# A change to a kernel

A Trainium2 kernel in Tile. Each change is traced through the code before it is run; then its result is given, and at the end why.

## The inputs

From the reference program:

~~~python
D_MODEL = 1024
BATCH = 1
SEQ = 1024
DEPTH = 1
MEM_LEN = 256
MIX_WIDTH = D_MODEL // 2
N_BRANCH = 4
GDN_HEADS = 4
GDN_HEAD_DIM = MIX_WIDTH // GDN_HEADS
GDN_CHUNK = 64
GDN_CONV = 4
S5_GROUP = 16
S5_GROUPS = MIX_WIDTH // S5_GROUP
S5_STATE = 64
LRU_BLOCKS = 8
LRU_BLOCK = MIX_WIDTH // LRU_BLOCKS
LRU_CONV = 4
LRU_C = 8.0
SC_CONV = 3
XA_HEADS = 4
XA_HEAD_DIM = D_MODEL // XA_HEADS
D_FF = 128 * ((8 * D_MODEL // 3 + 127) // 128)
FFN_CONV = 3
EPS = 1e-6
IN_SIZES = (3 * MIX_WIDTH, MIX_WIDTH, 2 * GDN_HEADS, 2 * GDN_HEADS, MIX_WIDTH, MIX_WIDTH, MIX_WIDTH,
            MIX_WIDTH, MIX_WIDTH, MIX_WIDTH, N_BRANCH * D_MODEL)
IN_WIDTH = sum(IN_SIZES)
kernel_name = "hybrid_parallel_gated_bidir_encoder"
~~~

The reference program's inputs, by name, type and shape:

~~~text
x: float32 [1, 1024, 1024]
mem: float32 [1, 256, 1024]
mix_norm: float32 [1, 1024]
w_in: float32 [1, 1024, 9232]
gdn_conv: float32 [1, 4, 1536]
gdn_a_log: float32 [1, 2, 4]
gdn_dt_bias: float32 [1, 2, 4]
gdn_out_norm: float32 [1, 128]
s5_lambda_re: float32 [1, 2, 32, 64]
s5_lambda_im: float32 [1, 2, 32, 64]
s5_log_step: float32 [1, 2, 32]
s5_b_re: float32 [1, 2, 32, 64, 16]
s5_b_im: float32 [1, 2, 32, 64, 16]
s5_c_re: float32 [1, 2, 32, 16, 64]
s5_c_im: float32 [1, 2, 32, 16, 64]
s5_d: float32 [1, 512]
s5_glu_w: float32 [1, 512, 512]
s5_glu_b: float32 [1, 512]
lru_conv_w: float32 [1, 4, 512]
lru_conv_b: float32 [1, 512]
lru_gate_a_w: float32 [1, 2, 8, 64, 64]
lru_gate_a_b: float32 [1, 2, 512]
lru_gate_x_w: float32 [1, 2, 8, 64, 64]
lru_gate_x_b: float32 [1, 2, 512]
lru_lambda: float32 [1, 2, 512]
sc_conv: float32 [1, 3, 512]
w_branch: float32 [1, 4, 512, 1024]
w_mix_out: float32 [1, 1024, 1024]
xa_norm: float32 [1, 1024]
xa_mem_norm: float32 [1, 1024]
xa_w_q: float32 [1, 1024, 1024]
xa_w_kv: float32 [1, 1024, 2048]
xa_w_o: float32 [1, 1024, 1024]
ffn_norm: float32 [1, 1024]
ffn_w_up: float32 [1, 1024, 5632]
ffn_conv_w: float32 [1, 3, 5632]
ffn_conv_b: float32 [1, 5632]
ffn_w_down: float32 [1, 2816, 1024]
final_norm: float32 [1024]
~~~

## The kernel

This version passes the check below. Parts that the changes do not touch are left out, as marked.

~~~python
import math
from contextlib import ExitStack
from functools import partial
import numpy as np
import concourse.bass as bass
import concourse.tile as tile
from concourse import mybir
from concourse._compat import with_exitstack
F32 = mybir.dt.float32
F32R = mybir.dt.float32r
AF = mybir.ActivationFunctionType
ALU = mybir.AluOpType
AX = mybir.AxisListType
PSUM = bass.MemoryType.PSUM
DRAM = bass.MemoryType.DRAM
P = 128
S = 1024
D = 1024
KD = 8
NFF = 22
EPS = 1e-6
ADD, SUB, MUL, MAX, MIN = ALU.add, ALU.subtract, ALU.mult, ALU.max, ALU.min
# ... lines 23 to 56 left out
def _layout(i):
    f = lambda n: np.asarray(i[n])
    cols = lambda v: v.reshape(-1, P).T
    taps = lambda w: w.reshape(w.shape[0], -1, P).transpose(2, 1, 0).reshape(P, -1)
# ... lines 61 to 84 left out
    rows = lambda x: x.reshape(-1, 8, P).transpose(2, 1, 0)
# ... lines 86 to 96 left out
class _K:
    def __init__(self, ctx, tc, a):
        self.tc, self.nc, self.a = tc, tc.nc, a
        nc = self.nc
        pool = lambda **k: ctx.enter_context(tc.tile_pool(**k))
        self.const = pool(name="const", bufs=1)
        self.wp = pool(name="wp", bufs=3)
        self.dram = pool(name="dram", bufs=1, space=DRAM)
        self.pp = pool(name="pp", bufs=2, space=PSUM)
        self.sm = pool(name="sm", bufs=4, space=PSUM)
        self.vec = self.const.tile([P, NV], F32, name="vec")
        nc.sync.dma_start(self.vec, a["vec"])
        self.cst = {}
        self.ident = self.const.tile([P, P], F32, name="ident")
        nc.sync.dma_start(self.ident, a["cst"][:, 0:P])
        self.ones = self.const.tile([P, P], F32, name="ones")
        nc.vector.memset(self.ones, 1.0)
        self.mhalf = self.const.tile([P, 8], F32, name="mhalf")
        nc.scalar.activation(self.mhalf, self.ones[:, 0:8], AF.Copy, scale=-0.5)
        self.th = self.dram.tile([32, P, S], F32, name="thd")
        self.yd = self.dram.tile([4, 4, P, S], F32, name="yd")
        self.lo = "pool"
    def v(self, name, i=0, n=1):
        o = _OFF[name] + i
        return self.vec[:, o:o + n]
    def split(self, hi, lo, src, eng=None):
        self.nc.scalar.activation(hi, src, AF.Copy)
        e = self.nc.gpsimd if (eng or self.lo) == "pool" else self.nc.vector
        e.tensor_tensor(lo, src, hi.bitcast(F32), SUB)
    def weights(self, src, kt=8, pool=None):
        pool, step = pool or self.wp, 4
        def part(k, n):
            raw = pool.tile([P, step, P], F32, name="wr")[:, :n]
            wh = pool.tile([P, step, P], F32R, name="wh")[:, :n]
            wl = pool.tile([P, step, P], F32R, name="wl")[:, :n]
            self.nc.sync.dma_start(raw, src[:, k:k + n])
            self.split(wh, wl, raw)
            return wh, wl
        return [(lambda k=k: part(k, min(step, kt - k))) for k in range(0, kt, step)]
    def mm3(self, ps, parts, rh, rl, n=S):
        step = min(n, 512)
        nb = len(parts)
        k = -1
        for b, part in enumerate(parts):
            wh, wl = part()
            m = wh.shape[1]
            for i in range(m):
                k += 1
                for j, (w, r) in enumerate(((wh, rh), (wh, rl), (wl, rh))):
                    first, last = k == 0 and j == 0, b == nb - 1 and i == m - 1 and j == 2
                    for o in range(0, n, step):
                        self.nc.tensor.matmul(ps[:, o:o + step], w[:, i], r[:, k, o:o + step], start=first, stop=last)
                    if not last:
                        yield True
    def proj(self, src, rh, rl, kt=8):
        ps = self.pp.tile([P, S], F32, name="pp")
        yield from self.mm3(ps, self.weights(src, kt), rh, rl)
        return ps
    def run(self, gen):
        while True:
            try:
                next(gen)
            except StopIteration as e:
                return e.value
    def stt(self, out, in0, s, in1, op0, op1):
        self.nc.vector.scalar_tensor_tensor(out, in0, s, in1, op0, op1)
    def tt(self, out, a, b, op, eng=None):
        (eng or self.nc.vector).tensor_tensor(out, a, b, op)
    def ts(self, out, a, s1, s2, op0, op1=None, eng=None):
        e = eng or self.nc.vector
        if op1 is None:
            e.tensor_scalar(out, a, s1, None, op0)
        else:
            e.tensor_scalar(out, a, s1, s2, op0, op1)
    def conv(self, out, src, taps, left, bias=0.0):
        n = out.shape[-1]
        self.nc.scalar.activation(out, src, AF.Identity, bias=bias, scale=taps[:, left:left + 1])
        for j in range(taps.shape[-1]):
            s = j - left
            if s < 0:
# ... lines 177 to 196 stand in the diff
    def rstd(self, pool, ss, scale, eps):
        n = ss.shape[-1]
        r = pool.tile([P, 8], F32, name="rstd")[:, :n]
        self.ts(r, ss, scale, eps, MUL, ADD)
        self.nc.gpsimd.tensor_tensor(r, r, self.mhalf[:, :n], ALU.pow)
        return r
    def sumsq(self, pool, x, n, accs):
        if not accs:
            acc = pool.tile([P, S], F32, name="sqa", bufs=1)[:, :n]
            self.nc.scalar.activation(acc, x, AF.Square)
            accs.append(acc)
        else:
            sq = pool.tile([P, S], F32, name="hn")[:, :n]
            self.nc.scalar.activation(sq, x, AF.Square)
            self.tt(accs[0], accs[0], sq, ADD)
    def normed(self, pool, xs, acc, gain, hh, hl):
        r = self.rstd(pool, self.colsum(acc, 8), 1.0 / D, EPS)
        yield
        ps = self.rows(pool, r, 8)
        for k in range(KD):
            t = pool.tile([P, S], F32, name="hn")
            for i, p in enumerate(ps):
                c = slice(512 * i, 512 * i + 512)
# ... lines 220 to 234 stand in the diff
            self.nc.scalar.activation(out[:, 512 * i:512 * i + p.shape[-1]], p, AF.Copy)
        yield out
class Fill:
    def __init__(self):
        self.queue, self.mid = [], False
    def add(self, *gens):
        self.queue += gens
    def step(self):
        while self.queue:
            try:
                self.mid = next(self.queue[0])
                return True
            except StopIteration:
                self.queue.pop(0)
                self.mid = False
        return False
    def __call__(self, n):
        for _ in range(n):
            if not self.step():
                break
    def flush(self):
        while self.mid:
            self.step()
    def drain(self):
        while self.step():
            pass
class SPhase:
    def __init__(self, K, ctx, hh, hl, fill):
        self.K, self.nc, self.tc, self.fill = K, K.nc, K.tc, fill
        self.hh, self.hl = hh, hl
        self.pool = ctx.enter_context(K.tc.tile_pool(name="sp", bufs=1))
        self.ring = ctx.enter_context(K.tc.tile_pool(name="spr", bufs=1))
    def parts(self, *boxes):
        at = []
        def part(w):
            if not at or at[-1] + w > S:
                at.append(0)
                self.box = self.big(boxes[len(at) - 1])
            at[-1] += w
            return self.box[:, at[-1] - w:at[-1]]
        return part
    def big(self, n):
        return self.ring.tile([P, S], F32, name=n)
# ... lines 278 to 280 left out
        K, nc = self.K, self.nc
# ... lines 282 to 308 left out
        K, nc = self.K, self.nc
# ... lines 310 to 317 left out
        K, nc = self.K, self.nc
# ... lines 319 to 332 left out
                ps = K.pp.tile([P, S], F32, name="pp")
# ... lines 334 to 359 left out
        K, nc, tc = self.K, self.nc, self.tc
        G = 32
        part = self.parts("xc", "gl")
# ... lines 363 to 372 left out
        st, lr, th, mag = t(), t(), t(), t()
# ... lines 374 to 455 left out
        K, nc = self.K, self.nc
        ps = self.K.run(self.project(S5U + j))
# ... lines 458 to 463 left out
        K = self.K
# ... lines 465 to 477 left out
        K, nc, fill = self.K, self.nc, self.fill
        s5 = self.s5
        late = []
# ... lines 481 to 493 left out
                ps = K.sm.tile([P, 4, P], F32, name="sm")
# ... lines 495 to 500 left out
                pl = K.sm.tile([P, 512], F32, name="sm")[0:16, 0:480].rearrange("p (g n) -> p g n", g=2)
# ... lines 502 to 513 left out
                pv = K.sm.tile([P, 4, P], F32, name="sm")
# ... lines 515 to 527 left out
        K, nc = self.K, self.nc
        ps = K.sm.tile([P, 4, P], F32, name="sm")
        for g in range(4):
            nc.tensor.transpose(ps[:, g], tT[:, g], K.ident)
        tt = self.ring.tile([P, 4, P], F32, name="tt")
# ... lines 533 to 535 left out
        K, nc = self.K, self.nc
# ... lines 537 to 542 left out
        K = self.K
# ... lines 544 to 567 left out
    def s5_out(self, o):
        K, nc, H, s5 = self.K, self.nc, self.H, self.s5
# ... lines 570 to 576 left out
        tt = self.ring.tile([P, 4, P], F32, name="tT", bufs=2)
        nc.sync.dma_start(tt, self.tb[o])
        E = self.big("L").rearrange("p (i g c) -> p i g c", i=2, g=4)
# ... lines 580 to 585 left out
        ps = K.sm.tile([P, 4, P], F32, name="sm")
# ... lines 587 to 590 left out
        y = self.ring.tile([P, 4, P], F32, name="tt")
# ... lines 592 to 597 left out
        K, nc = self.K, self.nc
# ... lines 599 to 649 left out
    def __init__(self, K, ctx):
        self.K = K
        self.c = ctx.enter_context(K.tc.tile_pool(name="gs", bufs=1))
        self.t = lambda n, dt=F32: self.c.tile([P, 2, 4, 8], dt, name=f"g_{n}")
    def run(self, hh, hl, part):
        K, nc, t = self.K, self.K.nc, self.t
# ... lines 656 to 659 left out
        wh = self.c.tile([P, 8, 16], F32R, name="wbah")
        wl = self.c.tile([P, 8, 16], F32R, name="wbal")
        K.split(wh, wl, w, "dve")
        ps = K.pp.tile([P, S], F32, name="pp")[0:16]
        yield from K.mm3(ps, [lambda: (wh, wl)], hh, hl)
        row = part(S)[0:16]
        nc.scalar.activation(row, ps, AF.Copy)
        yield False
        pt = K.sm.tile([P, 512], F32, name="sm")[:, 0:P].rearrange("p (t c) -> p t c", c=16)
# ... lines 669 to 684 left out
        pg = K.sm.tile([P, 512], F32, name="sm")[:, 0:P].rearrange("p (a d n) -> p a d n", a=2, d=2)
# ... lines 686 to 689 left out
        dn = lambda x: x.rearrange("p d h t -> p d (h t)")
# ... lines 691 to 705 left out
class GPhase:
    def __init__(self, K, ctx, hh, hl, fill, sc):
        self.K, self.nc, self.tc, self.fill = K, K.nc, K.tc, fill
        self.hh, self.hl = hh, hl
# ... lines 710 to 728 left out
        self.idr, self.neg, self.one = cr[0], cr[1:3], cr[3]
# ... lines 730 to 734 left out
    def t3(self, n, pool=None, u=8, dt=F32):
        return (pool or self.p).tile([P, u, P], dt, name=n)
    def proj(self, blk):
        return self.K.proj(self.K.a["wi"][blk], self.hh, self.hl)
    def silu2(self, blk, ps, out=None):
        K, nc = self.K, self.nc
        c, th = self.w(0), self.w(1)
        K.conv(c, ps, K.v("gconv", 4 * blk, 4), 2)
        nc.scalar.activation(th, c, AF.Tanh, scale=0.5)
# ... lines 744 to 751 left out
        K = self.K
# ... lines 753 to 760 left out
        K, nc = self.K, self.nc
        x = x if len(x.shape) == 3 else x.rearrange("p (a b) -> p a b", a=8)
        for q in range(2):
            ps = K.sm.tile([P, 4, P], F32, name="sm")
# ... lines 765 to 769 left out
        K, nc = self.K, self.nc
        x = x.rearrange("p (a b) -> p a b", a=8)
        ss = self.r.tile([P, 8], F32, name="kss")
        pss = []
        for q in range(2):
            ps = K.sm.tile([P, 4, P], F32, name="sm")
# ... lines 776 to 786 left out
        K, nc = self.K, self.nc
        o = self.t3(name)
        for q in range(2):
            ps = K.sm.tile([P, 4, P], F32, name="sm")
# ... lines 791 to 794 left out
    def heads(self):
        K, nc, fill = self.K, self.nc, self.fill
        half = lambda gen, n: [next(gen) for _ in range(n)]
        self.diag(0)
        raw = K.run(self.proj(QKV + 4))
        self.decays(0)
        for h in range(4):
# ... lines 802 to 816 left out
            E, PT = self.E, self.t3("PT", u=16)
# ... lines 818 to 857 left out
        both = self.t3("Bn", u=16, dt=F32R)
        self.dg = [both[:, 0:8], both[:, 8:16], self.t3("G", dt=F32R), self.t3("dgl", dt=F32R)]
# ... lines 860 to 863 left out
    def decays(self, h):
        K, nc = self.K, self.nc
        E = self.E = self.t3("E", u=16)
        for d in range(2):
            for q in range(2):
                ps = K.sm.tile([P, 4, P], F32, name="sm")
# ... lines 870 to 880 left out
        K, nc, E = self.K, self.nc, self.E
        Bn = self.Bn = self.t3("Bn", u=16)
        for q in range(4):
            ps = K.sm.tile([P, 4, P], F32, name="sm")
# ... lines 885 to 888 left out
        K, nc, E = self.K, self.nc, self.E
        d4 = lambda x: x.rearrange("p (d u) c -> p d u c", d=2)
        sm = self.sm16
# ... lines 892 to 913 left out
        K, nc, fill = self.K, self.nc, self.fill
        E, Bn, hf, Y, sm = self.E, self.Bn, self.half, self.Y, self.sm16
# ... lines 916 to 920 left out
        p1 = K.sm.tile([P, 16, 32], F32, name="sm")[0:64]
# ... lines 922 to 934 left out
        p2 = K.sm.tile([P, 16, 32], F32, name="sm")[0:64]
# ... lines 936 to 943 left out
        prev = z
        fill(2)
        zt, t1 = sm("zt", 64), sm("t1", 64)
        lo, hi = slice(0, 64), slice(64, P)
        ps = [K.sm.tile([P, 8, 64], F32, name="sm") for d in range(2)]
# ... lines 949 to 963 left out
        ps = [K.sm.tile([P, 8, 64], F32, name="sm") for d in range(2)]
# ... lines 965 to 973 left out
        K, nc, fill = self.K, self.nc, self.fill
        o = self.o = self.t3("QK")
        St = [None, None]
        sm = lambda n, p=self.p: p.tile([P, P], F32, name=n)
# ... lines 978 to 980 left out
        for step in range(8):
            cs = (step, 7 - step)
            col = lambda x, d: x[:, d, h, cs[d]:cs[d] + 1]
            bank = lambda: K.sm.tile([P, 4, P], F32, name="sm")
# ... lines 985 to 1026 left out
        K, nc, o = self.K, self.nc, self.o
# ... lines 1028 to 1039 left out
    def finish(self, h):
        K, nc, o = self.K, self.nc, self.o
        fl = lambda x: x.rearrange("p a b -> p (a b)")
        sq = self.t3("w0")
        nc.scalar.activation(fl(sq), fl(o), AF.Square)
        ss = self.r.tile([P, 8], F32, name="oss")
        nc.vector.tensor_reduce(ss, sq, AX.X, ADD)
        r = self.power("or", ss, 1.0 / P, self.qs)
        K.tt(o, o, r.unsqueeze(2).to_broadcast([P, 8, P]), MUL)
    def finish_out(self, h):
        K, nc, o, zs = self.K, self.nc, self.o, self.zs
        for q in range(2):
            ps = K.sm.tile([P, 512], F32, name="sm")
# ... lines 1053 to 1058 left out
    ps = yield from K.proj(K.a["wi"][GT + i], hh, hl)
    t = pool.tile([P, S], F32, name="tho")
    K.nc.scalar.activation(t, ps, AF.Tanh, scale=0.5)
    K.nc.sync.dma_start(K.th[i], t)
    yield False
def branches(K, big):
    nc, tc = K.nc, K.tc
    mg = big.tile([P, 2, KD, S], F32R, name="big")
    with tc.tile_pool(name="bry", bufs=4) as ry, tc.tile_pool(name="brr", bufs=2) as r, \
            tc.tile_pool(name="br", bufs=1) as p:
        acc = p.tile([P, KD, S], F32, name="acc")
        for n, m in enumerate((1, 2, 3, 0)):
            y = r.tile([P, 2, 4, S], F32R, name="yhl")
            sc = 0.25 if m < 2 else 0.5
            for k in range(4):
                raw = ry.tile([P, S], F32, name="yraw")
# ... lines 1075 to 1090 left out
def mem_kv(K, norm):
    nc, tc, a = K.nc, K.tc, K.a
    M = 256
    K.kvd = K.dram.tile([16, P, M], F32, name="kvd")
    with tc.tile_pool(name="kv", bufs=1) as p, tc.tile_pool(name="kvr", bufs=2) as r, \
            tc.tile_pool(name="kvw", bufs=5) as w:
# ... lines 1097 to 1101 left out
        acc, row, late = [], None, []
        for k in range(KD):
            K.gained(r, x[:, k], k, "xamn", hm[:, 0], hm[:, 1], acc)
        rr = K.rrow(r, p, acc[0], M)
        steps = (1, 5, 8)
        for i in range(16):
            ps = K.sm.tile([P, 512], F32, name="sm")[:, :M]
            parts = K.weights(a["wkv"][i], pool=w) if i else [lambda x=x: x for x in ready]
            g = K.mm3(ps, parts, hm[:, 0], hm[:, 1], n=M)
            if i in (1, 2):
                for _ in range(18):
                    next(g)
                row = next(rr)
            if i in steps:
                next(norm)
            K.run(g)
            late.append((i, ps))
            while late and row is not None:
                j, ps = late.pop(0)
                t = r.tile([P, M], F32, name="kvt")
                K.tt(t, ps, row, MUL)
                nc.sync.dma_start(K.kvd[j], t)
def memory(K, p, kT, vt):
    nc = K.nc
    M = 256
    for i in range(KD):
        t = p.tile([P, M], F32, name="kvl", bufs=2)
        nc.sync.dma_start(t, K.kvd[8 + i])
        ps = K.sm.tile([P, 512], F32, name="sm")[:, :M].rearrange("p (b c) -> p b c", b=2)
        for b in range(2):
            nc.tensor.transpose(ps[:, b], t[:, b * P:b * P + P], K.ident)
        c = slice(i * P, i * P + P)
        nc.scalar.activation(vt[:, 0, :, c], ps, AF.Copy)
        K.tt(vt[:, 1, :, c], ps, vt[:, 0, :, c].bitcast(F32), SUB)
        t = p.tile([P, M], F32, name="kvl", bufs=2)
# ... lines 1137 to 1149 stand in the diff
            next(rr)
        ps = K.run(g)
        if i == 0:
            row = next(rr)
# ... lines 1154 to 1159 stand in the diff
    M = 256
    h, t = UNITS[n]
    c = slice(t * P, t * P + P)
    ps = K.sm.tile([P, 512], F32, name="sm")[:, :M]
    for k in range(2):
        d = 2 * h + k
        for i, (x, y) in enumerate(((0, 0), (0, 1), (1, 0))):
            nc.tensor.matmul(ps, qt[:, x, d, c], kT[:, y, d], start=k == 0 and i == 0, stop=k == 1 and i == 2)
    st = p.tile([P, 4], F32, name="st", bufs=4)
    nc.vector.reduce_max(st[:, 0:1], ps, axis=AX.X)
    K.ts(st[:, 1:2], st[:, 0:1], -0.0625, None, MUL)
    e = p.tile([P, M], F32, name="pe", bufs=4)
    nc.scalar.activation(e, ps, AF.Exp, bias=st[:, 1:2], scale=0.0625, accum_out=st[:, 2:3])
    nc.vector.reciprocal(st[:, 3:4], st[:, 2:3])
    K.ts(e, e, st[:, 3:4], None, MUL)
    return e
AHEAD = 3
def attend(K, p, pe, qt, ot, kT, vt, es):
    nc = K.nc
    M = 256
    def weigh(e, pt, t):
        pq = K.sm.tile([P, 512], F32, name="sm")[:, :M].rearrange("p (b c) -> p b c", b=2)
        for b in range(2):
            nc.tensor.transpose(pq[:, b], e[:, b * P:b * P + P], K.ident)
        c = slice(t % 4 * P, t % 4 * P + P)
        nc.scalar.activation(pt[:, 0, :, c], pq, AF.Copy)
        K.tt(pt[:, 1, :, c], pq, pt[:, 0, :, c].bitcast(F32), SUB)
    def values(h, q, pt):
        for k in range(2):
            d = 2 * h + k
            ps = K.pp.tile([P, S], F32, name="pp")[:, :512]
            v = vt[:, :, :, d * P:d * P + P]
# ... lines 1192 to 1200 stand in the diff
        if n < len(UNITS):
            es[n] = scores(K, pe, qt, kT, n)
        m = n - AHEAD
        h, t = UNITS[m]
        if t % 4 == 0:
            pt = p.tile([P, 2, 2, 512], F32R, name="pt", bufs=2)
        weigh(es.pop(m), pt, t)
        for v in list(pv):
            if next(v, 0) == 0:
                pv.remove(v)
        if t % 4 == 3:
            pv.append(values(h, t // 4, pt))
# ... lines 1213 to 1304 stand in the diff
    K = _K(ctx, tc, a)
    nc = tc.nc
    big = ctx.enter_context(tc.tile_pool(name="big", bufs=1))
    h = big.tile([P, 2, KD, S], F32R, name="big")
    hh, hl = h[:, 0], h[:, 1]
    with tc.tile_pool(name="xin", bufs=2) as xp:
        X = xp.tile([P, KD, S], F32, name="X", bufs=1)
        def norm():
            acc = []
            for k in range(KD):
                nc.sync.dma_start(X[:, k], a["x"][:, k])
                K.sumsq(xp, X[:, k], S, acc)
            yield
            yield from K.normed(xp, lambda k: X[:, k], acc[0], "mixn", hh, hl)
        mem_kv(K, norm())
    K.lo = "dve"
    fill = Fill()
    with tc.tile_pool(name="tho", bufs=1, side="right") as tp, ExitStack() as gs:
        gates = [gate_tile(K, tp, i, hh, hl) for i in range(32)]
        sc = Scalars(K, gs)
        with ExitStack() as c:
            s = SPhase(K, c, hh, hl, fill)
# ... lines 1327 to 1338 left out
            for go in sc.run(hh, hl, s.parts("xc", "gl", "cm0")):
                if not go:
                    fill(waits.pop(0))
            K.lo = "pool"
            for _ in scan:
# ... lines 1344 to 1348 left out
            fill(48)
            s.s5_glu()
            fill.drain()
        K.lo = "pool"
        fill.add(*gates[6:])
        with ExitStack() as c:
            g = GPhase(K, c, hh, hl, fill, sc)
            g.heads()
# ... lines 1357 to 1367 stand in the diff
                acc = []
                with tc.tile_pool(name="x1", bufs=1) as xp:
                    for j in range(KD):
# ... lines 1371 to 1395 stand in the diff
    arrays = _layout(inputs)
    nc = bacc.Bacc("TRN2", target_bir_lowering=False, num_devices=1)
    aps = {n: nc.dram_tensor(f"in_{n}", x.shape, mybir.dt.from_np(x.dtype), kind="ExternalInput").ap()
           for n, x in arrays.items()}
    out = nc.dram_tensor("out", (P, KD, S), F32, kind="ExternalOutput").ap()
    with tile.TileContext(nc, schedule_with_timeline_sim=True) as tc:
        tile_trunk(tc, aps, out)
    r = run_bass_kernel_spmd(nc, [{f"in_{n}": x for n, x in arrays.items()}], core_ids=[0])
    y = np.asarray(r.results[0]["out"])
    return np.ascontiguousarray(y.transpose(2, 1, 0).reshape(1, S, D))
~~~

## The check

Each version is built for the chip and then run in the instruction-level simulator with its race detector on. The run must end, and the outputs must be finite and agree with the reference within bounds. A version can fail by a data race, a semaphore race, a deadlock, NaN or inf, wrong values, a read of memory that it has not written, or a refusal by the build. The simulator fills memory that was never written with NaN and refuses most reads of bytes that still belong to an earlier tile. Tile gives a tile its slot at its first write; tiles of one tag take their slots in the order in which the code first writes them, while other ready work may be reordered; a deadlock over slots is found when the kernel is built.

## Change 1, to the kernel above

~~~diff
--- before.py
+++ after.py
@@ -177,20 +177,19 @@
                 self.stt(out[:, -s:], src[:, :n + s], taps[:, j:j + 1], out[:, -s:], MUL, ADD)
             elif s > 0:
                 self.stt(out[:, :n - s], src[:, s:], taps[:, j:j + 1], out[:, :n - s], MUL, ADD)
-    def rows(self, pool, col, nt, gp=False):
-        dg = pool.tile([P, 8, P], F32, name="dg", bufs=1)[:, :nt]
-        self.tt(dg, self.ident.unsqueeze(1).to_broadcast([P, nt, P]), col.unsqueeze(2).to_broadcast([P, nt, P]), MUL,
-                self.nc.gpsimd if gp else None)
+    def rows(self, pool, col, nt, name="dg", ps=None):
+        dg = pool.tile([P, max(nt, 4), P], F32, name=name, bufs=1)[:, :nt]
+        self.tt(dg, self.ident.unsqueeze(1).to_broadcast([P, nt, P]), col.unsqueeze(2).to_broadcast([P, nt, P]), MUL)
         f = dg.rearrange("p a b -> p (a b)")
         out = []
         for o in range(0, nt * P, 512):
             e = min(512, nt * P - o)
-            ps = self.sm.tile([P, 512], F32, name="sm")[:, :e]
-            self.nc.tensor.matmul(ps, self.ones, f[:, o:o + e], start=True, stop=True)
-            out.append(ps)
+            p = self.sm.tile([P, 512], F32, name="sm")[:, :e] if ps is None else ps[:, o:o + e]
+            self.nc.tensor.matmul(p, self.ones, f[:, o:o + e], start=True, stop=True)
+            out.append(p)
         return out
-    def colsum(self, acc, nt):
-        ss = self.sm.tile([P, 512], F32, name="sm")[:, :nt]
+    def colsum(self, acc, nt, ss=None):
+        ss = self.sm.tile([P, 512], F32, name="sm")[:, :nt] if ss is None else ss
         for t in range(nt):
             self.nc.tensor.matmul(ss[:, t:t + 1], acc[:, t * P:(t + 1) * P], self.ones[:, 0:1], start=True, stop=True)
         return ss
@@ -220,15 +219,16 @@
                 self.stt(t[:, c], xs(k)[:, c], self.v(gain, k), p, MUL, MUL)
             self.split(hh[:, k], hl[:, k], t, "dve")
         yield
-    def residual(self, pool, x, ps, j, gain, hh, hl, accs):
-        self.tt(x, x, ps, ADD)
-        self.gained(pool, x, j, gain, hh, hl, accs)
+    def scaled(self, x, j, gain, hi, lo):
+        self.nc.scalar.activation(hi, x, AF.Copy, scale=self.v(gain, j))
+        self.stt(lo, x, self.v(gain, j), hi.bitcast(F32), MUL, SUB)
     def gained(self, pool, x, j, gain, hh, hl, accs):
-        self.nc.scalar.activation(hh[:, j], x, AF.Copy, scale=self.v(gain, j))
-        self.stt(hl[:, j], x, self.v(gain, j), hh[:, j].bitcast(F32), MUL, SUB)
+        self.scaled(x, j, gain, hh[:, j], hl[:, j])
         self.sumsq(pool, x, x.shape[-1], accs)
-    def rrow(self, pool, keep, acc, n=S):
+    def rrow(self, pool, keep, acc, n=S, over=None):
         r = self.rstd(pool, self.colsum(acc, n // P), 1.0 / D, EPS)
+        if over is not None:
+            self.nc.vector.reciprocal(over, r)
         yield
         out = keep.tile([P, n], F32, name="rrow")
         for i, p in enumerate(self.rows(pool, r, n // P)):
@@ -1137,13 +1137,13 @@
         nc.sync.dma_start(t, K.kvd[i])
         K.split(kT[:, 0, i], kT[:, 1, i], t, "dve")
         yield
-def queries(K, xr, hx, qt, acc, ahead):
-    rr = K.rrow(xr, xr, acc)
+def queries(K, xr, hx, qt, acc, ahead, keep, rcol):
+    rr = K.rrow(xr, keep, acc, over=rcol)
     row = None
     for i in range(KD):
         if i == KD - 1:
             ahead()
-        g = K.proj(K.a["wq"][i], hx[:, 0], hx[:, 1])
+        g = K.proj(K.a["wq"][i], *hx.parts())
         if i == 0:
             for _ in range(14):
                 next(g)
@@ -1154,6 +1154,7 @@
         t = xr.tile([P, S], F32, name="hn")
         K.tt(t, ps, row, MUL)
         K.split(qt[:, 0, i], qt[:, 1, i], t, "dve")
+    return row
 UNITS = [(h, t) for h in range(4) for t in range(8)]
 def scores(K, p, qt, kT, n):
     nc = K.nc
@@ -1192,9 +1193,8 @@
             for n, _ in enumerate(K.mm3(ps, [lambda: (v[:, 0], v[:, 1])], pt[:, 0], pt[:, 1], 512)):
                 if n == 2:
                     yield
-            c = slice(512 * q, 512 * q + 512)
-            nc.scalar.activation(ot[:, 0, d, c], ps, AF.Copy)
-            K.tt(ot[:, 1, d, c], ps, ot[:, 0, d, c].bitcast(F32), SUB)
+            nc.scalar.activation(ot.at(0, d, q), ps, AF.Copy)
+            K.tt(ot.at(1, d, q), ps, ot.at(0, d, q).bitcast(F32), SUB)
             yield
     pv = []
     for n in range(AHEAD, len(UNITS) + AHEAD):
@@ -1213,92 +1213,412 @@
     for v in pv:
         for _ in v:
             pass
-def ffn(K, X, hf, acc, xr, out):
-    nc, tc, a = K.nc, K.tc, K.a
-    groups = [(4 * i, min(4, NFF - 4 * i)) for i in range((NFF + 3) // 4)]
-    with tc.tile_pool(name="ff", bufs=2) as r:
-        rr = K.rrow(xr, xr, acc)
-        row = []
-        def up(f0, n):
-            gs = []
-            for i in range(n):
-                f = f0 + i
-                c = [r.tile([P, S], F32, name=f"c{b}", bufs=1) for b in range(2)]
-                for b in range(2):
-                    fb = f + NFF * b
-                    g = K.proj(a["wup"][fb], hf[:, 0], hf[:, 1])
-                    if not row:
-                        for _ in range(14):
-                            next(g)
-                        next(rr)
-                    ps = K.run(g)
-                    if not row:
-                        row.append(next(rr))
-                    t = r.tile([P, S], F32, name="ut")
-                    K.tt(t, ps, row[0], MUL)
-                    K.conv(c[b], t, K.v("fconv", 3 * fb, 3), 1, K.v("fconvb", fb))
-                nc.scalar.activation(c[0], c[0], AF.Silu)
-                K.tt(c[0], c[0], c[1], MUL)
-                g = r.tile([P, 2, S], F32R, name="g", bufs=7)
-                K.split(g[:, 0], g[:, 1], c[0], "dve")
-                gs.append(g)
-            return gs
-        def down(f0, n, gs):
-            for j in range(KD):
-                wh, wl = K.weights(a["wdn"][j][:, f0:f0 + n], n)[0]()
-                ps = K.pp.tile([P, S], F32, name="pp")
-                for i, g in enumerate(gs):
-                    for q, (w, x) in enumerate(((wh, 0), (wh, 1), (wl, 0))):
-                        for o in (0, 512):
-                            nc.tensor.matmul(ps[:, o:o + 512], w[:, i], g[:, x, o:o + 512], start=i == 0 and q == 0,
-                                             stop=i == n - 1 and q == 2)
-                K.tt(X[:, j], X[:, j], ps, ADD)
-        def part(f0, n, gs, step, c, early):
-            acc = sq = None
-            for j in range(KD):
-                wh, wl = K.weights(a["wdn"][j][:, f0:f0 + n], n)[0]()
-                ps = K.pp.tile([P, S], F32, name="pp")[:, :512]
-                for i, g in enumerate(gs):
-                    for k, (w, x) in enumerate(((wh, 0), (wh, 1), (wl, 0))):
-                        nc.tensor.matmul(ps, w[:, i], g[:, x, c], start=i == 0 and k == 0, stop=i == n - 1 and k == 2)
-                K.tt(X[:, j, c], X[:, j, c], ps, ADD)
-                if j > 1:
-                    K.tt(acc, acc, sq, ADD)
-                sq = xr.tile([P, S], F32, name="hn")[:, :512] if j else xr.tile([P, S], F32, name="sqa")[:, :512]
-                nc.scalar.activation(sq, X[:, j, c], AF.Square)
-                acc = acc if j else sq
-                if j in step:
-                    yield
-            K.tt(acc, acc, sq, ADD)
-            yield
-            r = K.rstd(xr, K.colsum(acc, 4), 1.0 / D, EPS)
-            yield
-            row = K.rows(xr, r, 4, early)[0]
-            if early:
-                rs = xr.tile([P, S], F32, name="rrow")[:, :512]
-                nc.scalar.activation(rs, row, AF.Copy)
-                row = rs
-            for j in range(KD):
-                if early and j < 4:
-                    nc.scalar.activation(X[:, j, c], X[:, j, c], AF.Copy, scale=K.v("finn", j))
-                    nc.gpsimd.tensor_tensor(X[:, j, c], X[:, j, c], row, MUL)
+class Quarters:
+    class Part:
+        def __init__(self, q, x):
+            self.q, self.x = q, x
+        def __getitem__(self, i):
+            _, k, c = i
+            return self.q.at(self.x, k, c.start // 512)
+    def __init__(self, pool):
+        self.t = [quarter(pool, n) for n in range(4)]
+    def at(self, x, k, h):
+        return self.t[2 * h + k // 4][:, x, k % 4]
+    def parts(self):
+        return self.Part(self, 0), self.Part(self, 1)
+def quarter(pool, n, dt=F32R):
+    return pool.tile([P, 2, 4, 512], dt, name=f"bigq{n}")
+class Seven:
+    def __init__(self, K, raws, sets, src):
+        self.K, self.raws, self.sets, self.src = K, raws, sets, src
+        self.n = [0, 0]
+        self.a, self.x, self.w = {}, {}, {}
+    def raw(self, m=4):
+        self.n[0] += 1
+        pool = self.raws[self.n[0] % len(self.raws)]
+        return pool.tile([P, 4, P], F32, name="wr", bufs=self.raws.count(pool))[:, :m]
+    def fetch(self, key, src):
+        t = self.a[key] = self.raw(src.shape[1])
+        self.K.nc.sync.dma_start(t, src)
+    def load(self, f, i):
+        if f < len(self.src):
+            self.fetch((f, i), self.src[f][i in (1, 2)][:, 4 * (i > 1):4 * (i > 1) + 4])
+    def put(self, key, s):
+        m = s.shape[1]
+        self.n[1] += 1
+        pool = self.sets[self.n[1] % len(self.sets)]
+        n = self.sets.count(pool)
+        wh = pool.tile([P, 4, P], F32R, name="wh", bufs=n)[:, :m]
+        wl = pool.tile([P, 4, P], F32R, name="wl", bufs=n)[:, :m]
+        self.K.split(wh, wl, s, "pool")
+        self.w[key] = wh, wl
+    def part(self, g):
+        K = self.K
+        f, i = divmod(g, 7)
+        a11, a21, a22, a12 = [self.a.get((f, k)) for k in range(4)]
+        if i == 1:
+            s = self.x[1] = self.raw()
+            K.tt(s, a21, a22, ADD)
+        elif i == 2:
+            s = self.x[2] = self.raw()
+            K.tt(s, self.x[1], a11, SUB)
+        elif i == 4:
+            s = a21
+            K.tt(s, a11, a21, SUB)
+        elif i == 5:
+            s = self.x[2]
+            K.tt(s, a12, s, SUB)
+        else:
+            s = {0: a11, 3: a12, 6: a22}[i]
+        self.put(g, s)
+    def product(self, key, ps, x, start, stop=None):
+        wh, wl = self.w.pop(key)
+        m = wh.shape[1]
+        for i in range(m):
+            xh, xl = x[i]
+            for j, (a, b) in enumerate(((wh, xh), (wh, xl), (wl, xh))):
+                last = i == m - 1 and j == 2
+                self.K.nc.tensor.matmul(ps, a[:, i], b, start=start and i == 0 and j == 0,
+                                        stop=last and stop is not False,
+                                        skip_group_check=stop is None and not start)
+LO, HI = slice(0, 512), slice(512, S)
+class Tail:
+    LEAD = 3
+    def __init__(self, K, tc, big, bq, ot, keep, rrow, rcol, x1d, out):
+        self.K, self.nc, self.a, self.tc = K, K.nc, K.a, tc
+        self.bq, self.ot, self.keep, self.rcol, self.x1d, self.out = bq, ot, keep, rcol, x1d, out
+        self.x2d = K.dram.tile([KD, P, S], F32, name="x2d")
+        self.gd = K.dram.tile([NFF, P, S], F32, name="gd")
+        self.rxa = rrow
+        o = big.tile([P, 2, KD, S], F32R, name="big").rearrange("p a k s -> p (a k s)")
+        o = o.rearrange("p (n h c) -> p n h c", h=2, c=512)
+        self.four = [[(o[:, 4 * n + k, 0], o[:, 4 * n + k, 1]) for k in range(4)] for n in range(4)]
+        self.wo = [(h, j, b) for h in range(2) for j in ((0, 4, 1, 5, 2, 6, 3, 7) if h else range(8)) for b in range(2)]
+        self.dn = []
+        for q in range(2):
+            for j in range(0, KD, 2):
+                fs = range(0, NFF, 4)
+                last = q == 1 and j == KD - 2
+                self.dn += [(q, i, f) for i in (j, j + 1) for f in fs] if last else \
+                    [(q, i, f) for f in fs for i in (j, j + 1)]
+        self.R = len(self.wo)
+        self.D = self.R + 7 * NFF
+        self.fetched = 0
+    def prepare(self, s):
+        W = self.W
+        if s < self.R:
+            W.put(("o", s), W.a["o", s])
+        elif s < self.D:
+            W.part(s - self.R)
+        elif s < self.D + len(self.dn):
+            W.put(("d", s - self.D), W.a["d", s - self.D])
+    def fetch(self, s):
+        W, a = self.W, self.a
+        while self.fetched < min(s + 7, self.R):
+            h, j, b = self.wo[self.fetched]
+            W.fetch(("o", self.fetched), a["wo"][j][:, 4 * b:4 * b + 4])
+            self.fetched += 1
+        if s < self.R:
+            if s >= self.R - 5 and s < self.R - 1:
+                W.load(0, s - self.R + 5)
+        elif s < self.D:
+            f, i = divmod(s - self.R, 7)
+            if i > 1 and (f or i > 3):
+                W.load(f + 1, i - 2)
+            elif f == 0 and i == 3:
+                W.load(1, 0)
+                W.load(1, 1)
+        if s >= self.D - 7:
+            n = s - self.D + 7
+            if n < len(self.dn):
+                q, j, f = self.dn[n]
+                W.fetch(("d", n), a["wdn"][j][:, f:min(f + 4, NFF)])
+    def behind(self, s):
+        self.prepare(s + self.LEAD)
+        self.fetch(s)
+    def run(self):
+        K, nc, tc = self.K, self.nc, self.tc
+        with ExitStack() as right:
+            side = lambda st, name, n=1: st.enter_context(tc.tile_pool(name=name, bufs=n, side="right"))
+            self.fe = fe = side(right, "fe")
+            xs = ExitStack()
+            self.xr = xr = side(xs, "xr2")
+            self.W = W = Seven(K, [K.wp] * 3 + [fe] * 5, [K.wp] * 3 + [fe] * 2,
+                               [(self.a["wup"][f], self.a["wup"][f + NFF]) for f in range(NFF)])
+            with tc.manual_schedule(engines={mybir.EngineType.DVE, mybir.EngineType.Activation, mybir.EngineType.Pool}):
+                self.products()
+                xs_close = xs.close
+                self.rows(right, side, xs_close)
+                self.down()
+    def products(self):
+        K, nc = self.K, self.nc
+        f32 = lambda: K.sm.tile([P, 512], F32, name="sm")
+        self.Q, self.B12, self.B22, R = [f32() for _ in range(4)]
+        self.g32 = self.xr.tile([P, KD, 512], F32, name="g32")
+        self.acc = [None, None]
+        self.o2 = [None] * 4
+        self.X, self.ps = {}, {}
+        row = None
+        self.fetch(-1)
+        for s in range(self.LEAD):
+            self.prepare(s)
+        for s, (h, j, b) in enumerate(self.wo):
+            u = s // 2
+            if b == 0:
+                x = self.X[u] = self.xr.tile([P, 512], F32, name="X", bufs=3)
+                nc.sync.dma_start(x, self.x1d[j][:, 512 * h:512 * h + 512])
+                pp = K.pp.tile([P, S], F32, name="pp")
+                self.ps[u] = pp[:, :512]
+            x = [[self.ot.at(p, 4 * b + i, h) for p in range(2)] for i in range(4)]
+            self.W.product(("o", s), self.ps[u], x, b == 0, b == 1)
+            self.behind(s)
+            if s == 0:
+                nc.scalar.activation(R, self.rxa[:, LO], AF.Copy)
+            if b == 0 and u:
+                self.post(u - 1, R)
+            if s == 16:
+                nc.scalar.activation(R, self.rxa[:, HI], AF.Copy)
+                self.row = self.keep.tile([P, S], F32, name="rrow")
+            if s == 17:
+                row = self.factor(0, self.B22)
+                next(row)
+            if s == 18:
+                next(row)
+        self.spare = pp[:, 512:]
+        self.last = lambda: self.post(2 * KD - 1, R)
+    def factor(self, h, ps):
+        K = self.K
+        c = slice(4 * h, 4 * h + 4)
+        r = K.rstd(self.xr, K.colsum(self.acc[h], 4, ps[:, 0:4]), 1.0 / D, EPS)
+        K.tt(r, r, self.rcol[:, c], MUL)
+        yield
+        p = K.rows(self.xr, r, 4, ps=ps)[0]
+        K.nc.scalar.activation(self.row[:, 512 * h:512 * h + 512], p, AF.Copy)
+        yield
+    def part(self, to, x, eng="dve"):
+        self.K.split(to[0], to[1], x, eng)
+    def post(self, u, R):
+        K, nc = self.K, self.nc
+        h, j, _ = self.wo[2 * u]
+        x, k = self.X.pop(u), j % 4
+        g, q = self.g32, self.Q
+        K.tt(x, x, self.ps.pop(u), ADD)
+        b = self.B22 if j > 3 else self.B12
+        if h == 0 and j % 2:
+            b = self.B12 if j > 3 else self.B22
+        K.stt(b, x, K.v("ffnn", j), R, MUL, MUL)
+        first = self.acc[h] is None
+        if first:
+            self.acc[h] = self.xr.tile([P, 512], F32, name=f"sqa{h}")
+        if h == 0:
+            self.part(self.four[2 * (j > 3)][k], b)
+            nc.scalar.activation(g[:, j], b, AF.Copy)
+        elif j < 4:
+            K.tt(g[:, k], b, g[:, k], SUB)
+            self.part(self.four[1][k], g[:, k])
+        else:
+            if k == 0:
+                self.o2[:2] = [self.pairs(quarter(self.bq, n)) for n in range(2)]
+            t3 = self.B12
+            self.part(self.four[3][k], b)
+            K.tt(t3, b, t3, SUB)
+            K.tt(b, b, g[:, k], SUB)
+            self.part(self.o2[0][k], b)
+            self.part(self.o2[1][k], t3)
+            K.tt(g[:, k + 4], g[:, k + 4], b, SUB)
+        nc.scalar.activation(self.acc[h] if first else q, x, AF.Square)
+        if not first:
+            K.tt(self.acc[h], self.acc[h], q, ADD)
+        nc.sync.dma_start(self.x2d[j][:, 512 * h:512 * h + 512], x)
+    def pairs(self, t):
+        return [(t[:, 0, k], t[:, 1, k]) for k in range(4)]
+    def rows(self, right, side, close):
+        K, nc, W, o2 = self.K, self.nc, self.W, self.o2
+        fe = self.fe
+        bank = lambda: K.sm.tile([P, 512], F32, name="sm")
+        prev = fp = None
+        self.gs = {}
+        for f in range(NFF):
+            t = c = None
+            for i in range(7):
+                s = self.R + 7 * f + i
+                p = 7 * f + i
+                if i == 0:
+                    if f:
+                        A, B = bank(), bank()
+                    else:
+                        ab = K.pp.tile([P, S], F32, name="pp")
+                        A, B = ab[:, LO], ab[:, HI]
+                    x1 = self.four[0]
+                    W.product(p, A, x1, True)
+                    if f == 0:
+                        nc.tensor.matmul(B, W.w[1][0][:, 0], x1[0][0], start=True, stop=True)
+                        self.last()
+                        o2[2:] = [self.pairs(quarter(self.bq, n)) for n in (2, 3)]
+                    nc.scalar.activation(B, A, AF.Copy)
+                elif i == 1:
+                    C = bank() if f else self.spare
+                    W.product(p, C, self.four[1], True)
+                    p5 = fe.tile([P, 512], F32, name="p5")
+                    nc.scalar.activation(p5, C, AF.Copy)
+                elif i == 2:
+                    W.product(p, B, o2[0], False)
+                    u2 = fe.tile([P, 512], F32, name="u2")
+                    nc.scalar.activation(u2, B, AF.Copy)
+                    if f == 0:
+                        pr = bank()
+                        row = self.factor(1, pr)
+                        next(row)
+                elif i == 3:
+                    W.product(p, A, self.four[2], False)
+                    if f == 0:
+                        next(row)
+                        close()
+                        self.gp = side(right, "gp", 4)
+                        fp = self.fp = side(right, "ff")
+                        W.raws = W.raws + [fp] * 3
+                    t = [fp.tile([P, S], F32, name=f"ut{b}") for b in range(2)]
+                    K.tt(t[0][:, LO], A, self.row[:, LO], MUL)
+                elif i == 4:
+                    W.product(p, B, o2[1], False)
+                    K.tt(t[1][:, HI], B, p5, ADD)
+                elif i == 5:
+                    W.product(p, C, self.four[3], False)
+                    K.tt(t[0][:, HI], C, u2, ADD)
+                    K.tt(t[0][:, HI], t[0][:, HI], self.row[:, HI], MUL)
+                    c = [K.pp.tile([P, S], F32, name="pp")]
+                    self.middle(f, 0, t, c)
                 else:
-                    if early and j == 4:
-                        yield
-                    K.stt(X[:, j, c], X[:, j, c], K.v("finn", j), row, MUL, MUL)
-                nc.sync.dma_start(out[:, j, c], X[:, j, c])
-            yield
-        last = None
-        for f0, n in groups:
-            g = up(f0, n)
-            if last:
-                down(*last)
-            last = (f0, n, g)
-        f0, n, gs = last
-        one, two = [part(f0, n, gs, (1, 5) if q else (), slice(512 * q, 512 * q + 512), not q) for q in range(2)]
-        with tc.manual_schedule(engines={mybir.EngineType.DVE}):
-            for g in (one, two, one, two, one, two, two, one, two):
-                next(g)
+                    W.product(p, B, o2[2], False)
+                    K.tt(t[1][:, LO], B, self.row[:, LO], MUL)
+                    K.tt(t[1][:, HI], t[1][:, HI], self.row[:, HI], MUL)
+                    c.append(K.pp.tile([P, S], F32, name="pp"))
+                    self.middle(f, 1, t, c)
+                    prev = self.after(f, t, c)
+                if i < 6 and prev and next(prev, 1):
+                    prev = None
+                self.behind(s)
+                if f == 0 and i in (1, 2):
+                    for k in (2 * i - 2, 2 * i - 1):
+                        self.part(o2[2][k], self.g32[:, k + 4])
+                if f == NFF - 2 and i in (1, 2, 3, 4):
+                    if i == 1:
+                        self.ring = [x for o in (o2[3], self.four[0], self.four[1], o2[0], self.four[2], self.four[3])
+                                     for x in o]
+                    self.gated(0, i - 1)
+                if f == NFF - 1 and i > 1:
+                    self.gated(0, i + 2)
+        self.prev = prev
+    def middle(self, f, b, t, c):
+        K = self.K
+        n = f + NFF * b
+        K.nc.scalar.activation(c[b], t[b], AF.Identity, bias=K.v("fconvb", n), scale=K.v("fconv", 3 * n + 1))
+    def after(self, f, t, c):
+        K = self.K
+        def taps(b):
+            for k, (o, i) in enumerate(((slice(1, S), slice(0, S - 1)), (slice(0, S - 1), slice(1, S)))):
+                w = K.v("fconv", 3 * (f + NFF * b) + 2 * k)
+                K.stt(c[b][:, o], t[b][:, i], w, c[b][:, o], MUL, ADD)
+        taps(0)
+        s = self.fp.tile([P, S], F32, name="sg", bufs=2)
+        K.nc.scalar.activation(s, c[0], AF.Silu)
+        yield
+        taps(1)
+        yield
+        K.tt(s, s, c[1], MUL)
+        K.nc.sync.dma_start(self.gd[f], s)
+        yield
+    def gated(self, q, f):
+        r = self.gp.tile([P, 512], F32, name="gr")
+        self.nc.sync.dma_start(r, self.gd[f, :, 512 * q:512 * q + 512])
+        g = self.gs[q, f] = self.ring[(NFF * q + f) % len(self.ring)]
+        self.part(g, r)
+    def down(self):
+        K, nc, W = self.K, self.nc, self.W
+        self.Xq = [quarter(self.bq, n, F32).rearrange("p a k c -> p (a k) c") for n in (1, 2)]
+        free = len(self.ring) - NFF
+        after = {0: (9, 10, 11), 1: (12, 13), 2: (14, 15), 3: (16, 17), 4: (18, 19), 5: (20,), 7: (21,)}
+        bank = lambda: K.sm.tile([P, 512], F32, name="sm")
+        ps, late, end = {}, [], None
+        self.sq = [None, None]
+        for n, (q, j, f) in enumerate(self.dn):
+            if (q, j) not in ps:
+                ps[q, j] = bank()
+                x = self.Xq[q][:, j]
+                nc.sync.dma_start(x, self.x2d[j, :, 512 * q:512 * q + 512])
+            m = min(4, NFF - f)
+            W.product(("d", n), ps[q, j], [self.gs[q, f + i] for i in range(m)], f == 0, f + m == NFF)
+            self.behind(self.D + n)
+            if self.prev and next(self.prev, 1):
+                self.prev = None
+            for g in after.get(n, ()):
+                self.gated(0, g)
+            if late and n % 2 == 0:
+                for x in late:
+                    self.total(*x)
+                late = []
+            if q == 0 and j == KD - 1:
+                lead = range(free + f, free + f + m)
+                for g in ([*range(free)] if f == 0 else []) + [*lead]:
+                    if g < NFF:
+                        self.gated(1, g)
+            if q == 1 and j == 1 and f in (4, 12):
+                next(end)
+            if f + m == NFF:
+                late.append((q, j, ps[q, j]))
+                if q == 0 and j == KD - 1:
+                    end = self.finish(0)
+        for x in late:
+            self.total(*x)
+        self.finish(1)
+    def total(self, q, j, ps):
+        K, nc = self.K, self.nc
+        x = self.Xq[q][:, j]
+        K.tt(x, x, ps, ADD)
+        if j == 0:
+            self.sq[q] = self.fp.tile([P, S], F32, name=f"ut{q}")
+        acc = self.sq[q]
+        last = q == 1 and j == KD - 1
+        if j == 0:
+            nc.scalar.activation(acc[:, :512], x, AF.Square)
+        elif last:
+            nc.scalar.activation(acc[:, 512:], x, AF.Square)
+        else:
+            if j % 2:
+                self.pq = K.pp.tile([P, S], F32, name="pp")
+            sq = self.pq[:, :512] if j % 2 else self.pq[:, 512:]
+            nc.scalar.activation(sq, x, AF.Square)
+            K.tt(acc[:, :512], acc[:, :512], sq, ADD)
+        if q == 1 and j < 3:
+            nc.scalar.activation(x, x, AF.Copy, scale=K.v("finn", j))
+    def finish(self, q):
+        g = self.final(q)
+        if q == 0:
+            return g
+        for _ in g:
+            pass
+    def final(self, q):
+        K, nc = self.K, self.nc
+        pp = K.pp.tile([P, S], F32, name="pp")
+        ss = pp[:, 0:4]
+        for x in range(1 + q):
+            for t in range(4):
+                c = 512 * x + t * P
+                nc.tensor.matmul(ss[:, t:t + 1], self.sq[q][:, c:c + P], K.ones[:, 0:1], start=x == 0, stop=True,
+                                 skip_group_check=x == 1)
+        r = K.rstd(self.fe, ss, 1.0 / D, EPS)
+        yield
+        row = K.rows(self.fe, r, 4, ps=pp[:, 512:])[0]
+        X = self.Xq[q]
+        rs = self.fe.tile([P, 512], F32, name="u2")
+        nc.scalar.activation(rs, row, AF.Copy)
+        for j in ((3, 4, 0, 5, 1, 6, 2, 7) if q else range(KD)):
+            if q and j < 3:
+                K.tt(X[:, j], X[:, j], rs, MUL, nc.gpsimd)
+            else:
+                K.stt(X[:, j], X[:, j], K.v("finn", j), row if q else rs, MUL, MUL)
+            nc.sync.dma_start(self.out[:, j, 512 * q:512 * q + 512], X[:, j])
+        yield
 @with_exitstack
 def tile_trunk(ctx, tc, a, out):
     ctx.enter_context(tc.manual_schedule(engines={mybir.EngineType.PE}))
@@ -1357,11 +1677,13 @@
             fill.drain()
     mg = branches(K, big)
     x1d = K.dram.tile([KD, P, S], F32, name="x1d")
-    right = ExitStack()
-    with tc.tile_pool(name="bq", bufs=1) as bq:
+    bs = ExitStack()
+    with tc.tile_pool(name="keep", bufs=1, side="right") as keep:
+        bq = bs.enter_context(tc.tile_pool(name="bq", bufs=1))
+        rcol = keep.tile([P, 8], F32, name="rcol")
         with tc.tile_pool(name="at", bufs=1) as at:
             with tc.tile_pool(name="xr", bufs=1) as xr:
-                hx = bq.tile([P, 2, KD, S], F32R, name="bigq")
+                hx = Quarters(bq)
                 kT = at.tile([P, 2, KD, 256], F32R, name="kT")
                 vt = at.tile([P, 2, 2, D], F32R, name="vt")
                 mem = memory(K, at, kT, vt)
@@ -1371,25 +1693,20 @@
                         x = xp.tile([P, S], F32, name="X")
                         nc.sync.dma_start(x, a["x"][:, j])
                         ps = K.run(K.proj(a["wmo"][j], mg[:, 0], mg[:, 1]))
-                        K.residual(xr, x, ps, j, "xan", hx[:, 0], hx[:, 1], acc)
+                        K.tt(x, x, ps, ADD)
+                        for h in range(2):
+                            K.scaled(x[:, 512 * h:512 * h + 512], j, "xan", hx.at(0, j, h), hx.at(1, j, h))
+                        K.sumsq(xr, x, S, acc)
                         nc.sync.dma_start(x1d[j], x)
                         next(mem)
                 qt = big.tile([P, 2, KD, S], F32R, name="big")
                 es = {}
-                queries(K, xr, hx, qt, acc[0], lambda: es.update({n: scores(K, at, qt, kT, n) for n in range(AHEAD)}))
+                rrow = queries(K, xr, hx, qt, acc[0],
+                               lambda: es.update({n: scores(K, at, qt, kT, n) for n in range(AHEAD)}), keep, rcol)
             with tc.tile_pool(name="att", bufs=1) as p:
-                ot = bq.tile([P, 2, KD, S], F32R, name="bigq")
+                ot = Quarters(bq)
                 attend(K, p, at, qt, ot, kT, vt, es)
-        xr = right.enter_context(tc.tile_pool(name="xr2", bufs=1, side="right"))
-        X = xr.tile([P, KD, S], F32, name="X")
-        hf = big.tile([P, 2, KD, S], F32R, name="big")
-        acc = []
-        for j in range(KD):
-            nc.sync.dma_start(X[:, j], x1d[j])
-            ps = K.run(K.proj(a["wo"][j], ot[:, 0], ot[:, 1]))
-            K.residual(xr, X[:, j], ps, j, "ffnn", hf[:, 0], hf[:, 1], acc)
-    ffn(K, X, hf, acc[0], xr, out)
-    right.close()
+        Tail(K, tc, big, bq, ot, keep, rrow, rcol, x1d, out).run()
 def kernel(**inputs):
     import concourse.bacc as bacc
     from concourse.bass_utils import run_bass_kernel_spmd
~~~

### Trace

1. The hunks, in order.
- `rows`, `colsum`: accept a caller's PSUM slice `ps`/`ss`; `dg` becomes `[P, max(nt,4), P]`.
- `residual` goes, `scaled` comes; `rrow` gains `over`, a reciprocal of `r`.
- `queries`: `rrow` lives in `keep`, reads `hx.parts()`, returns `row`.
- `attend.values`: writes `ot.at(x, d, q)`.
- `ffn` is replaced by `Quarters` (tags `bigq0..3`), `Seven` (tags `wr`, `wh`, `wl`) and `Tail` (pools `fe`, `xr2`, `gp`, `ff`; PSUM tags `sm`, `pp`; DRAM `x2d`, `gd`).
- `tile_trunk`: pool `keep` on the right, `bq` entered through `bs`, call of `Tail.run`.

2. `Quarters`. `at(x,k,h)` is `t[2*h + k//4][:, x, k%4]`, 512 wide. `mm3` asks for `r[:, k, o:o+512]` with o = 0, 512, so h = 0, 1. For k=5, o=512 that is `t[3][:, x, 1]`, which `K.scaled(..., hx.at(0,5,1), hx.at(1,5,1))` wrote. `values` covers d = 0..7, q = 0, 1, so all of `ot` is written before `products` reads it.

3. `rcol` and `rxa`. `queries` advances `rr` twice at i=0. The reciprocal into `rcol` comes before the first `yield`, and `row` is written after it. `self.row` takes tag `rrow` (bufs=1) at s=16, but its first write is in `factor(0)` at s=18, after the copy `R <- rxa[:, HI]`, the last read of `rxa`. The slot is free by then.

4. Weight prefetch. R = 32, D = 32 + 154 = 186. `fetch(-1)` loads `o` 0..5, and `prepare(0..2)` uses 0..2. `W.load(0, 0..3)` runs at s = 27..30. `part(0)` at s=29 needs a11 (s=27). `part(1)` at s=30 needs a21 and a22 (s=28, 29). `part(3)` at s=32 needs a12 (s=30). `W.w[1]` exists for the f=0 dummy matmul because `part(1)` ran at s=30. For f=1 the loads fall at i = 3, 3, 4, 5 of f=0, and `part(7)` runs at s=36 (i=4), after a11 arrived at i=3. The index `i-2 = 4` at i=6 loads a key nobody reads, with in-range slice `[:, 4:8]`.

5. PSUM slots. `Q, B12, B22, R` hold all four `sm` slots, so f=0 takes `ab` from `pp`. One `pp` slot holds `ps[15]` with `spare`; the other held `ps[14]`, released by `post(14)` at s=30. `pr = bank()` at i=2 follows `self.last()`, which ends `Q` and `R`. `c[0]` at i=5 reuses the `spare` tile after `K.tt(t[0][:, HI], C, u2, ADD)`. `c[1]` at i=6 reuses `ab` after the last read of B. No cycle appears on these trips.

6. Operands in `post`. `B12`, `B22`, `R`, `Q` come from `K.sm`, which is PSUM. `K.stt(b, x, K.v(...), R, MUL, MUL)` has one PSUM tensor input, R. `self.part(..., b)` defaults to "dve", so GpSimd stays off PSUM. For h=1 the order of j is 0, 4, 1, 5, ... At u=8 (j=0) `b = self.B12`. At u=9 (j=4) `b = self.B22` and `t3 = self.B12`, and the line is `K.tt(t3, b, t3, SUB)`.

Is that legal on VectorE? Both inputs, `B22` and `B12`, are PSUM tiles. The Trainium skill, "PSUM — Partial Sum Buffer", states that a VectorE instruction may take at most one tensor input from PSUM, and that the chip reads a second one as zeros without an error. Neither input here is a pointer scalar, and no line copies `B12` to SBUF first. The instruction is traced four times (u = 9, 11, 13, 15). It is an operand pair that the hardware rules do not allow. Were it let through with the chip's behaviour, `o2[1]` would hold `b` instead of `b - t3`, and product i=4 would be wrong.

7. The other new VectorE instructions. `K.tt(b, b, g[:, k], SUB)` has one PSUM input. `K.tt(t[1][:, HI], B, p5, ADD)` and `K.tt(t[0][:, HI], C, u2, ADD)` take SBUF copies as second input. `taps` reads `t[b]` from SBUF and `c[b]` from PSUM. The GpSimd multiply in `final` uses `rs`, an SBUF tile. Only the line of step 6 has two PSUM inputs.

8. Seeded accumulation. `nc.scalar.activation(B, A, AF.Copy)` seeds B, then `W.product(p, B, o2[0], False)` must add. ScalarE writes leave the written-bits alone, so B needs them set by an earlier matmul. At f=0 the 512-column dummy matmul sets them. The next `sm` tiles are first written in the order `pr` (at f=0), then A, B, C at f=1. If slots rotate in order, B lands on `B22`'s bank, fully written by `rows` in `factor(0)`. If it lands on `B12`'s bank, the last matmuls there were 256-column scores or transposes, and part of the seed is overwritten. This is a possible fault that depends on slot choice.

9. The ring. It has 24 entries. `gated(0, 0..3)` at f=20 fills `o2[3]`, which no product of `rows` reads. At f=21, g=4 (i=2) overwrites `four[0][0]`, last read at i=0; g=8 (i=6) overwrites `four[1][0]`, last read at i=1. `Xq` takes `bigq1` and `bigq2`, last read at i=4 and i=6 of f=21. `gd[21]` is written when `prev` reaches its third step at n=1 of `down`, and read at n=7. All reads follow their writes.

10. `final(1)`. `ss = pp[:, 0:4]` lies in one bank on all 128 partitions. At x=0 the matmuls t = 0..3 each have `start=True`. The Trainium skill, "PSUM — Partial Sum Buffer", states that such a matmul clears the bits of the whole bank on its quadrants and then sets only its own columns. After t=3 only column 3 is set. At x=1, `start=False`: columns 0, 1, 2 are overwritten with the j=7 squares from `acc[:, 512:]`, and only column 3 adds. Tokens 512..895 get a norm from 128 of 1024 features, so their outputs are about √8 too large. `skip_group_check` only silences a check. This is a finite error on every schedule, met at the very end of the run.

11. Space and pools, in KiB per partition: `big` 64, `bq` 64, `wp` 18, `keep` 4, `fe` 10+8+2+2+2 = 24, `gp` 8, `ff` 6+8+8 = 22, sum 204, plus `ident` and `ones` 1, small tiles and `vec`. `NV` is left out, so the byte total against about 208 cannot be formed. `bs` is never closed, so `bq` is still open when `big` closes; the Trainium skill does not say what follows from that. Both points could only add a refusal at build.

12. Ranking. The two-PSUM-input `tensor_tensor` of step 6 stands in the program on every schedule and is met first, when the kernel is built for the chip. The tight space and the open pool point the same way. If the build accepts all of it, step 10 makes the values wrong for certain, with step 8 as a further possibility. The forecast is a refusal by the build, with wrong values as the second outcome.

Verdict before the run: the build refuses it (chance of passing: 3 in 100).

### Result

The version was refused by the build.

~~~text
AssertionError: tensor_tensor: in0 and in1 cannot both be in PSUM; an instruction reads at most one non-scalar input from PSUM (copy one to SBUF first)
  line 1349, in run: self.products()
  line 1378, in products: self.post(u - 1, R)
  line 1424, in post: K.tt(t3, b, t3, SUB)
  line 164, in tt: (eng or self.nc.vector).tensor_tensor(out, a, b, op)
~~~

## Trying a fix

Step 6 found it: `tt` at line 164 refuses `in0`=`b` and `in1`=`t3` from line 1424. One operand must come from SBUF; the split in `four[3][k]` already supplies it without new space. Steps 10, 8 and 11 name the matmul order, seed and unclosed pool mended too.

~~~diff
--- before.py
+++ after.py
@@ -1422,5 +1422,7 @@
             t3 = self.B12
             self.part(self.four[3][k], b)
-            K.tt(t3, b, t3, SUB)
+            hi, lo = self.four[3][k]
+            K.tt(t3, hi.bitcast(F32), t3, SUB)
+            K.tt(t3, t3, lo.bitcast(F32), ADD)
             K.tt(b, b, g[:, k], SUB)
             self.part(self.o2[0][k], b)
@@ -1452,6 +1454,7 @@
                     x1 = self.four[0]
                     W.product(p, A, x1, True)
+                    if f < 2:
+                        nc.tensor.matmul(B, W.w[p + 1][0][:, 0], x1[0][0], start=True, stop=True)
                     if f == 0:
-                        nc.tensor.matmul(B, W.w[1][0][:, 0], x1[0][0], start=True, stop=True)
                         self.last()
                         o2[2:] = [self.pairs(quarter(self.bq, n)) for n in (2, 3)]
@@ -1602,9 +1605,8 @@
         pp = K.pp.tile([P, S], F32, name="pp")
         ss = pp[:, 0:4]
-        for x in range(1 + q):
-            for t in range(4):
+        for t in range(4):
+            for x in range(1 + q):
                 c = 512 * x + t * P
-                nc.tensor.matmul(ss[:, t:t + 1], self.sq[q][:, c:c + P], K.ones[:, 0:1], start=x == 0, stop=True,
-                                 skip_group_check=x == 1)
+                nc.tensor.matmul(ss[:, t:t + 1], self.sq[q][:, c:c + P], K.ones[:, 0:1], start=x == 0, stop=x == q)
         r = K.rstd(self.fe, ss, 1.0 / D, EPS)
         yield
@@ -1708,4 +1710,5 @@
                 attend(K, p, at, qt, ot, kT, vt, es)
         Tail(K, tc, big, bq, ot, keep, rrow, rcol, x1d, out).run()
+        bs.close()
 def kernel(**inputs):
     import concourse.bacc as bacc
~~~

Each subtraction now has one PSUM input; `hi` and `lo` together carry `b` up to the rounding of `lo`. Each column of `final` finishes its sum before the next start, and the seed of f=1 finds its bits set whichever slot it gets. No tile is added. What remains is what the assertion hid: roughly 205 KiB plus the unprinted `vec`, and slot order across the engines scheduled by hand. A pass is more likely than not. Chance of passing: 66 in 100.

The patched version passed the check.

The run confirms that the patched version builds and agrees with the reference; it was not run on a chip. The patch cures the fault: each of the two VectorE instructions that now form `t3` has one PSUM input. It adds the rounding of `lo` to `t3`, one VectorE instruction for each of the four `j` concerned, and a dummy matmul at f=1; in `final` the four `x=0` sums no longer all come before the `x=1` sums. Subtracting both parts of `four[0][k]` from `b` after `K.tt(b, b, g[:, k], SUB)` would give the same difference up to rounding; that was not run. The hunks for steps 8, 10 and 11 were not tested alone.

## Why change 1 failed

The rule that decides the case is a limit of VectorE: at most one tensor input from PSUM. The Trainium skill, "PSUM — Partial Sum Buffer", states it, and the builder asserts it while tracing. Before the change the residual `X` and the squares lay in SBUF, so each such instruction met at most one PSUM operand. The change keeps the scaled blocks of the feed-forward input in the PSUM tiles `B12` and `B22`, and `K.tt(t3, b, t3, SUB)` reads both.

On a chip. The build refuses this version, so no program exists and nothing reaches a chip.

The trace in hindsight. Step 6 decided it, with the right line and rule. Step 9 is false in placing the write of `gd[21]` at n=1 of `down`: `rows` creates `prev` at i=6 without advancing it, so its three steps run at n=0, 1 and 2, and the write is at n=2, still before the read at n=7. Step 11's sum of 204 holds; its doubt about the total rested on the left-out `NV`, and the patched version, which adds no tile, fits. It also closes `bq`, so the run does not show what leaving it open would have done. For step 8, the patched version extends the dummy matmul to f=1, and the seed there no longer depends on the slot. Step 10's fault was not run either, since the patched version reorders those loops.

To carry over. When a change keeps elementwise temporaries in PSUM tiles, resolve every alias such as `b` and `t3` to its pool in each branch and count the PSUM tensor inputs of each elementwise VectorE instruction, pointer scalars left out; more than one is refused.
